# A change to a kernel

A Trainium2 kernel in Tile for eight cores. Each change is traced through the code before it is run; then its result is given, and at the end why.

## The inputs

From the reference program:

~~~python
D_MODEL = 1024
BATCH = 1
SEQ = 128
DEPTH = 2
DEC_BATCH = 1
DEC_SEQ = 512
PAST_LEN = 128
GRID_W = 64
SC_WIDTH = D_MODEL // 2
SC_KERNEL = 3
N_HEADS = 8
QK_DIM = 64
V_DIM = 2 * QK_DIM
ATTN_WIDTH = N_HEADS * V_DIM
CF_WIDTH = D_MODEL // 2
CF_KERNEL = 31
D_FF = 4 * D_MODEL
N_BRANCH = 3
Q_BLOCK = 128
ROPE_BASE = 10000.0
EPS = 1e-6
IN_SIZES = (SC_WIDTH, SC_WIDTH, SC_WIDTH,
            N_HEADS * 2 * QK_DIM, N_HEADS * 2 * QK_DIM, ATTN_WIDTH,
            2 * CF_WIDTH, D_MODEL, D_MODEL, D_MODEL)
IN_COLS = 3 * SC_WIDTH + 2 * N_HEADS * 2 * QK_DIM + ATTN_WIDTH + 2 * CF_WIDTH + N_BRANCH * D_MODEL
kernel_name = "hybrid_diff_flow_gated_branches_step"
_drawn_inputs = setup_float32
def setup_float32(seed: int = 0) -> dict:
    key = jax.random.key(0)
    ks = jax.random.split(key, 40)
    def nrm(i, shape, scale):
        return jax.random.normal(ks[i], shape, jnp.float32) * scale
    def gain(i, shape):
        return 1.0 + 0.05 * jax.random.normal(ks[i], shape, jnp.float32)
    D, L = D_MODEL, DEPTH
    return {
        "x_prompt": nrm(0, (BATCH, SEQ, D), 1.0),
        "x_sample": nrm(1, (DEC_BATCH, DEC_SEQ, D), 1.0),
        "cache_k": nrm(2, (DEC_BATCH, L, PAST_LEN, N_HEADS, 2, QK_DIM), 1.0),
        "cache_v": nrm(3, (DEC_BATCH, L, PAST_LEN, N_HEADS, V_DIM), 1.0),
        "c": nrm(4, (DEC_BATCH, D), 1.0),
        "c_ctx": nrm(5, (D,), 1.0),
        "w_mod": nrm(6, (L, D, 6 * D), 0.5 * D ** -0.5),
        "b_mod": nrm(7, (L, 6 * D), 0.02),
        "g_pre_mix": gain(8, (L, D)),
        "g_post_mix": gain(9, (L, D)),
        "g_pre_mlp": gain(10, (L, D)),
        "g_post_mlp": gain(11, (L, D)),
        "w_in": nrm(12, (L, D, IN_COLS), D ** -0.5),
        "sc_conv_w": nrm(13, (L, SC_KERNEL, SC_WIDTH), SC_KERNEL ** -0.5),
        "sc_w_out": nrm(14, (L, SC_WIDTH, D), SC_WIDTH ** -0.5),
        "lam_q1": nrm(15, (L, QK_DIM), 0.1),
        "lam_k1": nrm(16, (L, QK_DIM), 0.1),
        "lam_q2": nrm(17, (L, QK_DIM), 0.1),
        "lam_k2": nrm(18, (L, QK_DIM), 0.1),
        "subln_g": gain(19, (L, V_DIM)),
        "attn_w_out": nrm(20, (L, ATTN_WIDTH, D), ATTN_WIDTH ** -0.5),
        "cf_conv_w": nrm(21, (L, CF_KERNEL, CF_WIDTH), CF_KERNEL ** -0.5),
        "cf_conv_b": nrm(22, (L, CF_WIDTH), 0.02),
        "cf_ln_g": gain(23, (L, CF_WIDTH)),
        "cf_ln_b": nrm(24, (L, CF_WIDTH), 0.02),
        "cf_w_out": nrm(25, (L, CF_WIDTH, D), CF_WIDTH ** -0.5),
        "cf_b_out": nrm(26, (L, D), 0.02),
        "w_o": nrm(27, (L, D, D), D ** -0.5),
        "w_ff1": nrm(28, (L, D, D_FF), D ** -0.5),
        "w_ff2": nrm(29, (L, D_FF, D), D_FF ** -0.5),
    }
def setup_float32(seed=0):
    import zlib
    import numpy as np
    out = dict(_drawn_inputs(seed))
    spreads = {}
    factors = {'g_post_mlp': 3.016,
     'lam_q1': 7.766,
     'lam_k1': 8.0,
     'lam_q2': 26.003,
     'lam_k2': 6.938,
     'subln_g': 24.623,
     'cf_conv_b': 8.0,
     'cf_ln_g': 27.529,
     'cf_ln_b': 64.0,
     'cf_b_out': 47.271,
     'g_post_mix': 2.789}
    for name, (base, spread) in spreads.items():
        noise = np.random.default_rng([zlib.crc32(name.encode()), seed]).standard_normal(out[name].shape)
        drawn = base * np.exp(spread * noise) if base else spread * noise
        out[name] = __import__('jax').numpy.asarray(drawn.astype(out[name].dtype))
    for name, factor in factors.items():
        out[name] = (out[name] * factor).astype(out[name].dtype)
    return out
def setup_inputs():
    return {k: jnp.asarray(v).astype(jnp.bfloat16) for k, v in setup_float32(0).items()}
~~~

## The kernel

This version passes the check below. Parts that the changes do not touch are left out, as marked.

~~~python
import contextlib
import math
import ml_dtypes
import numpy as np
import concourse.bass as bass
from concourse import mybir
BF = mybir.dt.bfloat16
F32 = mybir.dt.float32
ACT = mybir.ActivationFunctionType
ALU = mybir.AluOpType
AX = mybir.AxisListType
ENG = mybir.EngineType
GROUPS = [list(range(8))]
EPS = 1e-6
def input_shard_spec():
    return {}
def _tables():
    pos = np.arange(512)
    row, col = pos // 64, pos % 64
    inv = 10000.0 ** (-np.arange(16, dtype=np.float64) / 16)
    cos = np.zeros((128, 512), np.float32)
    sin = np.zeros((128, 512), np.float32)
# ... lines 23 to 30 left out
    ident = np.eye(128, dtype=np.float32)
# ... lines 32 to 34 left out
def kernel(tc, ins, outs):
    with contextlib.ExitStack() as ctx:
        _body(tc, ins, outs, ctx)
def _body(tc, ins, outs, ctx):
# ... lines 39 to 44 left out
    ap_ = ctx.enter_context(tc.sbuf_pool(name="acts", bufs=1))
    sp = ctx.enter_context(tc.sbuf_pool(name="small", bufs=4))
# ... lines 47 to 49 left out
    def bank(b, name, dtype=F32):
        return pP.tile([128, 512 if dtype == F32 else 1024], dtype, name=name, tag=f"b{b}{dtype}", offset=2048 * b)
    def bank2(b, name):
        return pP.tile([128, 1024], F32, name=name, tag=f"bb{b}", offset=2048 * b)
    turn = {"f": 0, "n": 0}
    def psF(name, dtype=F32):
        if turn["n"] == 1:
            return bank(6, name, dtype)
        ring = (6, 7) if turn["n"] == 0 else (6, 0, 1, 2)
        turn["f"] = (turn["f"] + 1) % len(ring)
        return bank(ring[turn["f"]], name, dtype)
    def pair(b, name):
        return [bank(b, name), bank(b + 1, name)]
    def mm(out, lhsT, rhs, start, stop):
        return nc.tensor.matmul(out, lhsT=lhsT, rhs=rhs, start=start, stop=stop)
    def half(t, h):
        return t[h][:, 0:320].rearrange("p (d t) -> p d t", t=80)
    def after(dma, inst):
        tc.add_manual_dep(dma.ins, inst.ins.name, mybir.DependencyInfo(mybir.DependencyClass.Sync, mybir.DependencyReason.DATA), reason="pace the loads")
    cst = cp.tile([128, 1472], BF, name="cst")
    nc.sync.dma_start(out=cst[:, 0:448], in_=table[:, 0:448])
    ident, ident2, blk, perm = cst[:, 0:128], cst[:, 128:192], cst[:, 192:320], cst[:, 320:448]
    cosT, sinT = cst[:, 448:960], cst[:, 960:1472]
    vec = cp.tile([80, 128], BF, name="vec")
# ... lines 74 to 76 left out
    xo = ap_.tile([80, 1024], BF, name="xo")
    nc.sync.dma_start(out=xo[0:64, :], in_=ins["x_sample"][0][bass.ds(pid * 64, 64), :])
    nc.sync.dma_start(out=xo[64:80, :], in_=ins["x_prompt"][0][bass.ds(pid * 16, 16), :])
    wmA = wp_.tile([128, 8, 256], BF, name="wmA", tag="wattn")
    nc.sync.dma_start(out=wmA[:], in_=wm[0].rearrange("(k p) c -> p k c", p=128)[:, :, bass.ds(pid * 256, 256)])
    bm = cp.tile([96, 128], BF, name="bm")
# ... lines 83 to 85 left out
    lamv = cp.tile([1, 4, 128], BF, name="lamv")
    for i, n in enumerate(("lam_q1", "lam_k1", "lam_q2", "lam_k2")):
        g.dma_start(out=lamv[0:1, i, :], in_=ins[n].rearrange("(a l) d -> a (l d)", a=1))
    W = {}
    def kp(w):
        return w.rearrange("(k p) c -> p k c", p=128)
    def small_loads():
        for c0 in (0, 64):
            nc.sync.dma_start(out=sv[0:62, c0:c0 + 64], in_=ins["cf_conv_w"].rearrange("l t c -> (l t) c")[:, bass.ds(pid * 64, 64)])
            nc.sync.dma_start(out=sv[62:68, c0:c0 + 64], in_=ins["sc_conv_w"].rearrange("l t c -> (l t) c")[:, bass.ds(pid * 64, 64)])
            nc.sync.dma_start(out=sv[68:70, c0:c0 + 64], in_=ins["cf_conv_b"][:, bass.ds(pid * 64, 64)])
            nc.sync.dma_start(out=sv[70:86, c0:c0 + 64], in_=ins["cf_ln_g"].rearrange("l (r c) -> (l r) c", c=64))
            nc.sync.dma_start(out=sv[86:102, c0:c0 + 64], in_=ins["cf_ln_b"].rearrange("l (r c) -> (l r) c", c=64))
        nc.sync.dma_start(out=sv[102:104, :], in_=ins["subln_g"][:, :])
        nc.sync.dma_start(out=cfb[0:1, :, :], in_=ins["cf_b_out"].rearrange("(a l) d -> a l d", a=1))
        nc.sync.dma_start(out=cst[:, 448:1472], in_=table[:, 448:1472])
    def load_win(l, between=None):
        wi = kp(ins["w_in"][l])
        qkv = wp_.tile([128, 8, 3, 128], BF, name="wqkv")
        r = []
        for j, o in enumerate((1536, 2560, 3584)):
            r.append(nc.sync.dma_start(out=qkv[:, :, j, :], in_=wi[:, :, bass.ds(pid * 128 + o, 128)]))
            if j == 2 and between is not None:
                between()
        ct = wp_.tile([128, 8, 5, 64], BF, name="wct")
        for slot, off in ((3, 1024), (4, 5120), (1, 512), (2, 4608), (0, 0)):
            r.append(nc.sync.dma_start(out=ct[:, :, slot, :], in_=wi[:, :, bass.ds(pid * 64 + off, 64)]))
        gt = wp_.tile([128, 8, 384], BF, name="wgt")
        for i in range(3):
            r.append(nc.sync.dma_start(out=gt[:, :, i * 128:i * 128 + 128], in_=wi[:, :, bass.ds(pid * 128 + 5632 + i * 1024, 128)]))
        W["qkv"], W["ct"], W["gt"] = qkv, ct, gt
        return r
    def load_cache(l):
        ck = wp_.tile([128, 128], BF, name="ck")
        r = [nc.sync.dma_start(out=ck[:], in_=ins["cache_k"][0, l].rearrange("t h c d -> t (h c d)")[:, bass.ds(pid * 128, 128)])]
        vall = wp_.tile([128, 5, 128], BF, name="vall")
        r.append(nc.sync.dma_start(out=vall[:, 0, :], in_=ins["cache_v"][0, l].rearrange("t h e -> t (h e)")[:, bass.ds(pid * 128, 128)]))
        W["ck"], W["vall"] = ck, vall
        return r
    def load_mid(l):
        aw = wp_.tile([128, 8, 1024], BF, name="wattn")
        sc = wp_.tile([128, 4, 1024], BF, name="wsc")
        cf = wp_.tile([128, 4, 1024], BF, name="wcf")
        wo = wp_.tile([128, 8, 1024], BF, name="wo")
        r = [nc.sync.dma_start(out=aw[:], in_=kp(ins["attn_w_out"][l])),
             nc.sync.dma_start(out=sc[:], in_=kp(ins["sc_w_out"][l])),
             nc.sync.dma_start(out=cf[:], in_=kp(ins["cf_w_out"][l])),
             nc.sync.dma_start(out=wo[:], in_=kp(ins["w_o"][l]))]
        W["aw"], W["sc"], W["cf"], W["wo"] = aw, sc, cf, wo
        return r
    def load_ff(l):
        f1 = wp_.tile([128, 8, 512], BF, name="wff1")
        f2 = wp_.tile([128, 4, 1024], BF, name="wff2")
        r = [nc.sync.dma_start(out=f1[:], in_=kp(ins["w_ff1"][l])[:, :, bass.ds(pid * 512, 512)]),
             nc.sync.dma_start(out=f2[:], in_=kp(ins["w_ff2"][l][bass.ds(pid * 512, 512), :]))]
        W["f1"], W["f2"] = f1, f2
        return r
    def const(name, shape, val, dt=F32):
        t = cp.tile(shape, dt, name=name)
        v.memset(t[:], val)
        return t
    ones = const("ones", [128, 128], 1.0, BF)
    n1024 = const("n1024", [128, 1], 1.0 / 1024, BF)
    n512b = const("n512b", [128, 2], 0.0, BF)
    v.memset(n512b[0:64, 0:1], 1.0 / 512)
    v.memset(n512b[64:128, 1:2], 1.0 / 512)
    mhalf = const("mhalf", [128, 2], -0.5)
    ones32 = const("ones32", [128, 128], 1.0)
    warm_src = const("warm_src", [128, 512], 0.0, BF)
    cfs = cp.tile([128, 544], BF, name="cfs")
    cfp = cp.tile([128, 160], BF, name="cfp")
    scs = cp.tile([128, 516], BF, name="scs")
    scp = cp.tile([128, 132], BF, name="scp")
    sv = cp.tile([104, 128], BF, name="sv")
    cfb = cp.tile([128, 2, 1024], BF, name="cfb")
    for t in (cfs, cfp, scs, scp, sv, cfb):
        v.memset(t[:], 0.0)
    def warm(n, cols=512):
        t = psF("warm")
        for _ in range(n):
            mm(t[:, 0:cols], ones[:], warm_src[:, 0:cols], True, True)
    dum = sp.tile([128, 1], F32, name="dum")
    s.activation(dum[:], mhalf[:, 0:1], ACT.Tanh)
    pv = psF("pv", BF)
    nc.tensor.transpose(pv[:, 0:16], vec[0:16, :], ident[0:16, 0:16])
    cv = cp.tile([128, 16], F32, name="cv")
    v.tensor_copy(cv[:], pv[:, 0:16])
    cth = cp.tile([128, 16], F32, name="cth")
    s.activation(cth[:], cv[:], ACT.Tanh, scale=0.5)
    cT = cp.tile([128, 2, 8], BF, name="cT")
    csil = cp.tile([128, 16], F32, name="csil")
    v.scalar_tensor_tensor(csil[:], cth[:], 1.0, cv[:], ALU.add, ALU.mult)
    v.tensor_scalar(cT[:].rearrange("p a k -> p (a k)"), csil[:], 0.5, None, ALU.mult)
    def mod_mm(pm, w, t, t_out):
        for k in range(8):
            mm(pm[:, t_out * 2:t_out * 2 + 2], w[:, k, t * 128:t * 128 + 128], cT[:, :, k], k == 0, k == 7)
    def send(stream, ops, kind):
        res = []
        with tc.collective(replica_groups=GROUPS, shared_outs=[o for o, _, _ in ops], sems=len(ops), stream=stream) as cc:
            incs = []
            for i, (o, a, pat) in enumerate(ops):
                incs.append(cc.remote_dma_broadcast_einops(o, a, remote_sem=cc.sems[i], **{kind: pat}))
            for i, (o, a, pat) in enumerate(ops):
                res.append(cc.wait_inc(cc.sems[i], incs[i], acquire=[o]))
        return res
    xres = ap_.tile([128, 8, 80], F32, name="xres")
    for hf in range(2):
        pt = psF("pxr", BF)
        for k in range(4):
            nc.tensor.transpose(pt[:, k * 80:k * 80 + 80], xo[:, (hf * 4 + k) * 128:(hf * 4 + k) * 128 + 128], ident[0:80, 0:80])
        v.tensor_copy(xres[:, hf * 4:hf * 4 + 4, :].rearrange("p k t -> p (k t)"), pt[:, 0:320])
    pv = psF("pv2", BF)
    nc.tensor.transpose(pv[:, 0:80], vec[:], ident[0:80, 0:80])
    vT = cp.tile([128, 80], F32, name="vT")
    v.tensor_copy(vT[:], pv[:, 0:80])
    pm = psF("pmA")
    for t in range(2):
        mod_mm(pm, wmA, t, t)
    mownA = ap_.tile([128, 4], F32, name="mownA")
    mown_i = v.tensor_copy(mownA[:], pm[:, 0:4])
    pb = psF("pb", BF)
    nc.tensor.transpose(pb[:, 0:96], bm[:], ident[0:96, 0:96])
    bT = cp.tile([128, 2, 48], F32, name="bT")
    v.tensor_copy(bT[:].rearrange("p l k -> p (l k)"), pb[:, 0:96])
    mallA = ap_.tile([128, 8, 4], F32, name="mallA")
    send("m", [(mallA[:], mownA[:], "R p f -> S p R f")], "repeat")
    sqt = ap_.tile([128, 8, 80], BF, name="sqt")
    def stat_mm(pr, k0, k1):
        for k in range(k0, k1):
            mm(pr[0:80, 0:1], sqt[:, k, :], n1024[:], k == 0, k == 7)
    def rstd_a(pr, eps):
        va = sp.tile([80, 1], F32, name="va")
        v.tensor_scalar(va[:], pr[0:80, 0:1], eps, None, ALU.add)
        return va
    def rstd_b(pr, va):
        rs = sp.tile([80, 1], BF, name="rs")
        g.tensor_tensor(rs[:], va[:], mhalf[0:80, 0:1], ALU.pow)
        mm(pr[:, 128:208], rs[:].broadcast_to([80, 128]), ident[0:80, 0:80], True, True)
        rb = sp.tile([128, 80], BF, name="rb")
        s.activation(rb[:], pr[:, 128:208], ACT.Copy)
        return rb
    def bc(rb):
        return rb[:].unsqueeze(1).broadcast_to([128, 4, 80])
    def post_norm_add(pt, gain, eps, ready=None, out=None):
        pg = ap_.tile([128, 8, 80], BF, name="pg")
        pr = psF("pr")
        for h in range(2):
            if ready is not None:
                ready(h)
            hs = slice(h * 4, h * 4 + 4)
            s.activation(sqt[:, hs], half(pt, h), ACT.Square)
            stat_mm(pr, h * 4, h * 4 + 4)
        for h in range(2):
            hs = slice(h * 4, h * 4 + 4)
            if h == 1:
                va = rstd_a(pr, eps)
                warm(2)
            v.tensor_tensor(pg[:, hs], half(pt, h), gain[:, hs], ALU.mult)
        rb = rstd_b(pr, va)
        warm(3)
        for h in range(2):
            hs = slice(h * 4, h * 4 + 4)
            v.tensor_tensor(pg[:, hs], pg[:, hs], bc(rb), ALU.mult)
        for h in range(2):
            hs = slice(h * 4, h * 4 + 4)
            v.tensor_tensor((xres if out is None else out)[:, hs], xres[:, hs], pg[:, hs], ALU.add)
    def pre_norm(S, H):
        pr = psF("pr2")
        xS = ap_.tile([128, 8, 80], BF, name="xS")
        for h in range(2):
            hs = slice(h * 4, h * 4 + 4)
            s.activation(sqt[:, hs], xres[:, hs], ACT.Square)
            stat_mm(pr, h * 4, h * 4 + 4)
        rb = None
        if S is not None:
            for h in range(2):
                hs = slice(h * 4, h * 4 + 4)
                v.tensor_tensor(xS[:, hs], xres[:, hs], S[:, hs], ALU.mult)
        va = rstd_a(pr, EPS)
        if S is not None:
            warm(2)
        rb = rstd_b(pr, va)
        if S is not None:
            warm(6)
        return rb, xS
    def pre_out(rb, xS, H):
        out = []
        for h in range(2):
            hs = slice(h * 4, h * 4 + 4)
            ho = ap_.tile([128, 4, 80], BF, name="hown", tag=f"hown{h}")
            v.tensor_tensor(xS[:, hs], xS[:, hs], bc(rb), ALU.mult)
            i = v.tensor_tensor(ho[:], xS[:, hs], H[:, hs], ALU.add)
            out += [ho[:, 0:2, :], ho[:, 2:4, :]]
        return out, i
    def gather_h(hown, tag):
        hh = [ap_.tile([128, 2, 8, 2, 80], BF, name=f"{tag}{i}") for i in range(2)]
        send("h", [(hh[i // 2][:, i % 2], hown[i], "R p k j -> S p R k j") for i in range(4)], "repeat")
        return lambda k: hh[k // 4][:, (k % 4) // 2, :, k % 2, :]
    rb0, xS0 = pre_norm(None, None)
    MOD = [cp.tile([128, 48, 2], F32, name=f"mod{l}") for l in range(2)]
    DER = [cp.tile([128, 4, 8, 2], F32, name=f"der{l}") for l in range(2)]
    def bias_mod(eng, l, a, b, src):
        eng.tensor_tensor(MOD[l][:, a:b, :].rearrange("p (r t) c -> p r t c", r=8), src,
                          bT[:, l, a:b].rearrange("p (r t) -> p r t", r=8).unsqueeze(3).broadcast_to([128, 8, (b - a) // 8, 2]), ALU.add)
    def derive(eng, l, i):
        b, add = ((1, 1.0), (2, 0.0), (4, 1.0), (5, 0.0))[i]
        gv = vT[:, 16 + i * 16 + l * 8:16 + i * 16 + l * 8 + 8].unsqueeze(2).broadcast_to([128, 8, 2])
        eng.scalar_tensor_tensor(DER[l][:, i, :, :], MOD[l][:, b * 8:b * 8 + 8, :], add, gv, ALU.add, ALU.mult)
    EXP = {}
    def expand(eng, l, n, dep=None):
        m, d = MOD[l], DER[l]
        src = {"S1": d[:, 0], "G1": d[:, 1], "S2": d[:, 2], "G2": d[:, 3], "H1": m[:, 0:8], "H2": m[:, 24:32]}[n]
        t = ap_.tile([128, 8, 80], BF, name=f"x{n}", tag=f"x{n}")
        for j0, j1, c in ((0, 64, 0), (64, 80, 1)):
            o, a = t[:, :, j0:j1], src[:, :, c:c + 1].broadcast_to([128, 8, j1 - j0])
            i = eng.tensor_copy(o, a)
            if dep is not None:
                after(i, dep)
        EXP[n] = t
    bias_mod(v, 0, 0, 16, mallA[:].rearrange("p r (t c) -> p r t c", c=2))
    derive(v, 0, 0)
    expand(v, 0, "S1")
    expand(g, 0, "H1")
    for h in range(2):
        hs = slice(h * 4, h * 4 + 4)
        v.tensor_tensor(xS0[:, hs], xres[:, hs], EXP["S1"][:, hs], ALU.mult)
    hown, hown_i = pre_out(rb0, xS0, EXP["H1"])
    hh = gather_h(hown, "h")
    first_loads = load_win(0, lambda: small_loads())
    first_loads += load_cache(0)
# ... lines 316 to 320 left out
    for i, (pool, tag) in enumerate(((ap_, "h20"), (ap_, "h21"), (wp_, "kva0"), (wp_, "kva1"), (wp_, "wmx"))):
        t = pool.tile([128, 8, 256], BF, name=f"wmB{i}", tag=tag)
        off = pid * 512 + 2048 + i * 256 if i < 2 else pid * 768 + (i - 2) * 256
        after(nc.sync.dma_start(out=t[:], in_=kp(wm[0 if i < 2 else 1])[:, :, bass.ds(off, 256)]), hown_i)
        wmB.append(t)
    mid_loads = load_mid(0)
    CW, SW, LNG, LNB, SUBG, CVB = [], [], [], [], [], []
    nlam = cp.tile([128, 2], F32, name="nlam")
    svT = cp.tile([128, 104], F32, name="svT")
    def setup_layer(l, dep=None):
        def dp(i):
            if dep is not None:
                after(i, dep)
        wpt = cp.tile([128, 32], BF, name=f"wpt{l}")
        dp(g.memset(wpt[:], 0.0))
        dp(g.tensor_scalar(wpt[64:128, 1:32], svT[64:128, l * 31:l * 31 + 31], 0.5, None, ALU.mult))
        dp(g.tensor_scalar(wpt[0:64, 0:31], svT[0:64, l * 31:l * 31 + 31], 0.5, None, ALU.mult))
        cw = cp.tile([128, 32, 64], BF, name=f"cw{l}")
        dp(g.tensor_tensor(cw[:], ident2.unsqueeze(1).broadcast_to([128, 32, 64]), wpt[:].unsqueeze(2).broadcast_to([128, 32, 64]), ALU.mult))
        CW.append(cw)
        sw = cp.tile([128, 2, 2, 64], BF, name=f"sw{l}")
        dp(g.memset(sw[:], 0.0))
        b0 = 62 + l * 3
        for (rows, i, b, tap) in ((64, 0, 0, 0), (0, 1, 0, 1), (64, 1, 0, 2), (0, 0, 1, 0), (64, 0, 1, 1), (0, 1, 1, 2)):
            dp(g.tensor_scalar(sw[rows:rows + 64, i, b, :], ident2[rows:rows + 64, :], svT[rows:rows + 64, b0 + tap:b0 + tap + 1], None, ALU.mult))
        SW.append(sw)
        CVB.append(svT[:, 68 + l:69 + l])
        lg = cp.tile([128, 2, 8], F32, name=f"lg{l}")
        dp(g.tensor_scalar(lg[:, 0, :], svT[:, 70 + l * 8:78 + l * 8], 0.5, None, ALU.mult))
        dp(g.tensor_scalar(lg[:, 1, :], svT[:, 86 + l * 8:94 + l * 8], 0.5, None, ALU.mult))
        LNG.append(lg[:, 0, :])
        LNB.append(lg[:, 1, :])
        sg = cp.tile([128, 1], F32, name=f"sg{l}")
        dp(g.tensor_scalar(sg[:], svT[:, 102 + l:103 + l], 1.0 - (0.8 - 0.6 * math.exp(-0.3 * l)), None, ALU.mult))
        SUBG.append(sg)
    def setup_lam():
        lpr = cp.tile([1, 2, 2, 64], F32, name="lpr")
        for i in range(2):
            v.tensor_tensor(lpr[0:1, i].rearrange("p l d -> p (l d)"), lamv[0:1, 2 * i, :], lamv[0:1, 2 * i + 1, :], ALU.mult)
        lsm = cp.tile([1, 4], F32, name="lsm")
        v.tensor_reduce(lsm[:], lpr[:].rearrange("p i l d -> p (i l) d"), AX.X, ALU.add)
        lex = cp.tile([1, 4], F32, name="lex")
        s.activation(lex[:], lsm[:], ACT.Exp)
        lng_ = cp.tile([1, 2], F32, name="lneg")
        v.tensor_tensor(lng_[:], lex[0:1, 2:4], lex[0:1, 0:2], ALU.subtract)
        for l in range(2):
            v.tensor_scalar(lng_[0:1, l:l + 1], lng_[0:1, l:l + 1], -(0.8 - 0.6 * math.exp(-0.3 * l)), None, ALU.add)
        pl = psF("pl")
        mm(pl[:, 0:2], ones32[0:1, :], lng_[:], True, True)
        v.tensor_copy(nlam[:], pl[:, 0:2])
    def setup_vectors():
        pv2 = psF("pv3", BF)
        nc.tensor.transpose(pv2[:, 0:104], sv[:], ident[0:104, 0:104])
        v.tensor_copy(svT[:], pv2[:, 0:104])
    kvout = [ap_.tile([128, 2, 128], BF, name=f"kvout{l}") for l in range(2)]
    kva = [None, None]
    for l in range(2):
        qkv, ct, gt, vall, ck = W["qkv"], W["ct"], W["gt"], W["vall"], W["ck"]
        sndY = ap_.tile([128, 8, 80], BF, name="sndY")
        sndO = ap_.tile([128, 8, 80], BF, name="sndO")
        sndG = [ap_.tile([128, 8, 80], BF, name=f"sndG{i}") for i in range(3)]
        rcvY = ap_.tile([128, 8, 80], BF, name="rcvY")
        rcvO = ap_.tile([128, 8, 80], BF, name="rcvO")
        rcvG = [ap_.tile([128, 8, 80], BF, name=f"rcvG{i}") for i in range(3)]
        def pmm(dst, lhs, k, smp):
            j0, j1 = (0, 64) if smp else (64, 80)
            return mm(dst.rearrange("p (r j) -> p r j", r=8), lhs, hh(k)[:, :, j0:j1], k == 0, k == 7)
        pq = [pair(2 * j, n) for j, n in enumerate(("pq", "pk", "pvv"))]
        def qkv_part(j, k0, k1):
            for k in range(k0, k1):
                i = pmm(pq[j][0][:, 0:512], qkv[:, k, j, :], k, True)
            for k in range(k0, k1):
                pmm(pq[j][1][:, 0:128], qkv[:, k, j, :], k, False)
            return i
        for j in range(3):
            qkv_part(j, 0, 2)
        qT = ap_.tile([128, 640], BF, name="qT")
        kT = ap_.tile([128, 768], BF, name="kT")
        raw = [ap_.tile([128, 512], BF, name=f"raw{j}") for j in range(2)]
        rdst = ((qT, 0, 512, 0.125), (kT, 128, 640, 1.0))
        def rope_a(j):
            dst, so, po, sc = rdst[j]
            s.activation(raw[j][:], pq[j][0][:, 0:512], ACT.Copy, scale=sc)
            s.activation(dst[:, po:po + 128], pq[j][1][:, 0:128], ACT.Copy, scale=sc)
        def rope_b(j):
            dst, so, po, sc = rdst[j]
            pw = psF("pw")
            mm(pw[:, 0:512], perm, raw[j][:], True, True)
            t1 = ap_.tile([128, 512], BF, name="rt1")
            t2 = ap_.tile([128, 512], BF, name="rt2")
            v.tensor_tensor(t1[:], raw[j][:], cosT, ALU.mult)
            v.tensor_tensor(t2[:], pw[:, 0:512], sinT, ALU.mult)
            v.tensor_tensor(dst[:, so:so + 512], t1[:], t2[:], ALU.add)
        if l == 0:
            setup_lam()
        last_qkv = qkv_part(0, 2, 8)
        rope_a(0)
        qkv_part(1, 2, 8)
        rope_a(1)
        rope_b(0)
        qkv_part(2, 2, 8)
        if l == 0:
            setup_vectors()
            setup_layer(0)
        vT_ = ap_.tile([128, 640], BF, name="vTs")
        s.activation(vT_[:, 0:512], pq[2][0][:, 0:512], ACT.Copy)
        s.activation(vT_[:, 512:640], pq[2][1][:, 0:128], ACT.Copy)
        rope_b(1)
        if l == 1:
            mid_loads = load_mid(1)
            for d in mid_loads[:3]:
                after(d, last_qkv)
            for n in ("G1", "S2", "H2", "G2"):
                expand(g, 1, n, last_qkv)
        xt = ap_.tile([128, 640], BF, name="xt")
        bgs = ap_.tile([128, 8, 40], BF, name="bgs")
        def fill_gen():
            w4 = lambda k: ct[:, k, 3:5, :].rearrange("p a c -> p (a c)")
            w2 = lambda k: ct[:, k, 1:3, :].rearrange("p a c -> p (a c)")
            for (smp, a, b, fs, sc_) in ((True, 0, 512, cfs, scs), (False, 512, 640, cfp, scp)):
                n = b - a
                step = 2 if smp else 8
                pt = psF("pxz")
                for k in range(8):
                    pmm(pt[:, 0:n], w4(k), k, smp)
                    if k % step == step - 1 and k < 7:
                        yield
                s.activation(xt[64:128, a:b], pt[64:128, 0:n], ACT.Tanh, scale=0.5)
                s.activation(xt[0:64, a:b], pt[0:64, 0:n], ACT.Copy)
                yield
                pt1 = psF("pca") if smp or not turn["n"] else bank(5, "pca")
                for k in range(8):
                    pmm(pt1[:, 0:n], w2(k), k, smp)
                    if k % step == step - 1 and k < 7:
                        yield
                v.scalar_tensor_tensor(fs[64:128, 15:15 + n], xt[64:128, a:b], 1.0, pt1[64:128, 0:n], ALU.add, ALU.mult)
                v.tensor_tensor(sc_[0:64, 1:1 + n], xt[0:64, a:b], pt1[0:64, 0:n], ALU.mult)
                v.tensor_copy(fs[0:64, 14:14 + n], fs[64:128, 15:15 + n])
                g.tensor_copy(sc_[64:128, 0:n], sc_[0:64, 1:1 + n])
                yield
            pb_ = psF("pbg")
            for k in range(8):
                for b in range(2):
                    mm(pb_[b * 64:b * 64 + 64, 0:320].rearrange("p (r j) -> p r j", r=8), ct[:, k, 0, :],
                       hh(k).rearrange("p r (j two) -> p r j two", two=2)[:, :, :, 1 - b], k == 0, k == 7)
                if k % 2 == 1 and k < 7:
                    yield
            s.activation(bgs[:].rearrange("p r j -> p (r j)"), pb_[:, 0:320], ACT.Copy)
            yield
            pcv = psF("pcv")
# ... lines 471 to 490 left out
            if l == 0:
# ... lines 492 to 496 left out
                mownB = ap_.tile([128, 20], F32, name="mownB")
                after(mid_loads[3], v.tensor_copy(mownB[:], pm[:, 0:20]))
                mallB = ap_.tile([128, 8, 20], F32, name="mallB")
# ... lines 500 to 511 left out
            for t in (1, 0, 2):
                for hf in range(2):
                    pg = psF("pg")
                    for k in range(8):
                        mm(pg[:, 0:320].rearrange("p (r j) -> p r j", j=80), gt[:, k, t * 128:t * 128 + 128], hh(k)[:, hf * 4:hf * 4 + 4, :], k == 0, k == 7)
                        if k == 3:
                            yield
                    i = s.activation(sndG[t][:, hf * 4:hf * 4 + 4, :], pg[:, 0:320].rearrange("p (r j) -> p r j", j=80), ACT.Sigmoid)
                    state["gate"] = i
                    if hf:
# ... lines 522 to 525 left out
        def fill(n):
            for _ in range(n):
                if next(fg, "end") == "end":
                    return False
            return True
        fill(4)
        pt = bank(4, "pvt", BF)
        for i in range(5):
            nc.tensor.transpose(pt[:, i * 128:i * 128 + 128], vT_[:, i * 128:i * 128 + 128], ident)
        nc.tensor.transpose(pt[:, 640:768], kT[:, 640:768], ident)
        nc.tensor.transpose(pt[:, 768:896], ck[:], ident)
        v.tensor_copy(kT[:, 0:128], pt[:, 768:896])
        v.tensor_copy(vall[:, 1:5, :].rearrange("p a e -> p (a e)"), pt[:, 0:512])
        s.activation(kvout[l][:, 1, :], pt[:, 512:640], ACT.Copy)
        s.activation(kvout[l][:, 0, :], pt[:, 640:768], ACT.Copy)
        PB = {}
        aT = ap_.tile([128, 5, 4, 128], BF, name="aT", tag="five")
        aTp = ap_.tile([128, 128], BF, name="aTp")
        on = ap_.tile([128, 5, 128], BF, name="on")
        exD = {}
        def scores(i, c):
            tiles = []
            if True:
                r0 = c * 64
                t = bank2(2 * c, "pS")
                if i < 4:
                    q0 = i * 128
                    mm(t[:, 0:512], qT[r0:r0 + 64, q0:q0 + 128], kT[r0:r0 + 64, 0:512], True, True)
                    mm(t[:, 512:640], qT[r0:r0 + 64, q0:q0 + 128], kT[r0:r0 + 64, 512:640], True, True)
                else:
                    mm(t[:, 0:128], qT[r0:r0 + 64, 512:640], kT[r0:r0 + 64, 640:768], True, True)
                nk = 640 if i < 4 else 128
                nm = sp.tile([128, 1], F32, name="nm")
                v.tensor_reduce(nm[:], t[:, 0:nk], AX.X, ALU.max, negate=True)
                tiles.append((t, nm, nk))
            return tiles
        def expo(i, c, tiles):
            t, nm, nk = tiles[c]
            e = ap_.tile([128, 640], BF, name="ex", tag=f"ex{i % 2}{c}")
            sm = sp.tile([128, 1], F32, name="sm")
            s.activation(e[:, 0:nk], t[:, 0:nk], ACT.Exp, bias=nm[:], accum_out=sm[:])
            exD[i, c] = (e, sm)
        def scale(i, c):
            e, sm = exD[i, c]
            rc = sp.tile([128, 1], F32, name="rc")
            v.reciprocal(rc[:], sm[:])
            d = sp.tile([128, 128], BF, name="dg")
            if c == 0:
                v.tensor_scalar(d[:], ident, rc[:], None, ALU.mult)
            else:
                v.tensor_scalar(d[:], ident, rc[:], nlam[:, l:l + 1], ALU.mult, ALU.mult)
            exD[i, c] = (e, d)
        def combine(i):
# ... lines 579 to 591 left out
        PO = {}
        def avmm(i):
# ... lines 594 to 600 left out
            osq = sp.tile([128, 128], BF, name="osq")
            oss = sp.tile([128, 1], F32, name="oss")
            s.activation(osq[:], po, ACT.Square, accum_out=oss[:])
            oms = sp.tile([128, 1], F32, name="oms")
            v.tensor_scalar(oms[:], oss[:], 1.0 / 128, EPS, ALU.mult, ALU.add)
            ors = sp.tile([128, 1], F32, name="ors")
            g.tensor_tensor(ors[:], oms[:], mhalf[:, 0:1], ALU.pow)
            return po, ors
        def o_scale(i, po, ors):
            v.tensor_scalar(on[:, i, :], po, ors[:], None, ALU.mult)
        def o_out(i):
            pot = PO[i][:, 128:192].bitcast(BF)
            nc.tensor.transpose(pot, on[:, i, :], ident)
            if i < 4:
                v.tensor_scalar(sndO[:, 2 * i:2 * i + 2, 0:64], pot.rearrange("p (r j) -> p r j", r=2), SUBG[l][:], None, ALU.mult)
            else:
                v.tensor_scalar(sndO[:, :, 64:80], pot.rearrange("p (r j) -> p r j", r=8), SUBG[l][:], None, ALU.mult)
        zr, yr = rcvY[:, :, 0:40], rcvY[:, :, 40:80]
        zc = ap_.tile([128, 8, 40], F32, name="zc")
        zq = ap_.tile([128, 8, 40], BF, name="zq")
        yp = ap_.tile([128, 4, 80], BF, name="yp")
        zp = ap_.tile([128, 4, 80], BF, name="zp")
        zt = ap_.tile([128, 8, 40], BF, name="zt")
        def packed(t, par, b):
            return t[par * 64:par * 64 + 64, :, :].rearrange("p r (j two) -> p r j two", two=2)[:, :, :, 1 - b]
        def unpacked(t, par, b):
            return t[b * 64:b * 64 + 64].rearrange("p (r q) j -> p r q j", q=2)[:, :, par, :]
        def ln1():
            pz = state["pz"] = bank(3, "pz")
            for r in range(8):
                mm(pz[:, 0:40], blk, rcvY[:, r, 0:40], r == 0, r == 7)
            v.tensor_tensor(zc[:], zr, pz[:, 0:40].unsqueeze(1).broadcast_to([128, 8, 40]), ALU.subtract)
            s.activation(zq[:], zc[:], ACT.Square)
            for par in range(2):
                for b in range(2):
                    g.tensor_copy(packed(yp, par, b), unpacked(yr, par, b))
        def ln2():
# ... lines 638 to 640 left out
            zva = sp.tile([40, 2], F32, name="zva")
            v.tensor_scalar(zva[:], pz[0:40, 64:66], EPS, None, ALU.add)
            zrs = state["zrs"] = sp.tile([40, 2], BF, name="zrs")
# ... lines 644 to 649 left out
        def ln3():
            pz, zrs = state["pz"], state["zrs"]
            for b in range(2):
                mm(pz[b * 64:b * 64 + 64, 128:168], zrs[:, b:b + 1].broadcast_to([40, 64]), ident[0:40, 0:40], True, True)
            v.tensor_tensor(zc[:], zc[:], pz[:, 128:168].unsqueeze(1).broadcast_to([128, 8, 40]), ALU.mult)
            v.tensor_tensor(zc[:], zc[:], LNG[l].unsqueeze(2).broadcast_to([128, 8, 40]), ALU.mult)
            v.tensor_tensor(zc[:], zc[:], LNB[l].unsqueeze(2).broadcast_to([128, 8, 40]), ALU.add)
        def ln4():
            s.activation(zt[:], zc[:], ACT.Tanh)
            for par in range(2):
                for b in range(2):
                    v.scalar_tensor_tensor(packed(zp, par, b), unpacked(zt, par, b), 1.0, unpacked(zc, par, b), ALU.add, ALU.mult)
# ... lines 662 to 665 left out
        for n in range(7):
# ... lines 667 to 678 left out
            if n == 4:
                s.activation(dum[:], mhalf[:, 0:1], ACT.Sigmoid)
                turn["n"] = 2
            if n < 6:
# ... lines 683 to 697 left out
        ln2()
        fill(1)
        ln3()
        fill(2)
        ln4()
        while fill(1):
            pass
        for d in load_ff(l):
            after(d, state["gate"])
        aw, sc, cf, wo = W["aw"], W["sc"], W["cf"], W["wo"]
        ya, yb, yc = pair(0, "ya"), pair(2, "yb"), pair(4, "yc")
        mt = ap_.tile([128, 3, 8, 80], BF, name="mt")
        def gate(gi, y, h):
            hs = slice(h * 4, h * 4 + 4)
            if gi == 2:
                v.tensor_tensor(mt[:, gi, hs], rcvG[gi][:, hs, :], half(y, h), ALU.mult)
            else:
                s.activation(mt[:, gi, hs], half(y, h), ACT.Copy)
                v.tensor_tensor(mt[:, gi, hs], rcvG[gi][:, hs, :], mt[:, gi, hs], ALU.mult)
        for d in range(8):
            for k in range(8):
                first_b = mm(half(yb, d // 4)[:, d % 4, :], aw[:, k, d * 128:d * 128 + 128], rcvO[:, k, :], k == 0, k == 7)
        for d in range(8):
            for k in range(4):
                mm(half(ya, d // 4)[:, d % 4, :], sc[:, k, d * 128:d * 128 + 128], yp[:, k, :], k == 0, k == 3)
        for h in range(2):
            gate(1, yb, h)
        for h in range(2):
            gate(0, ya, h)
            hs = slice(h * 4, h * 4 + 4)
            v.tensor_tensor(mt[:, 1, hs], mt[:, 1, hs], mt[:, 0, hs], ALU.add)
        for d in range(8):
            mm(half(yc, d // 4)[:, d % 4, :], cfb[:, l, d * 128:d * 128 + 128], ones[:, 0:80], True, False)
            for k in range(4):
                mm(half(yc, d // 4)[:, d % 4, :], cf[:, k, d * 128:d * 128 + 128], zp[:, k, :], False, k == 3)
            if d % 4 == 3:
                h = d // 4
                hs = slice(h * 4, h * 4 + 4)
                gate(2, yc, h)
                v.tensor_tensor(mt[:, 2, hs], mt[:, 2, hs], mt[:, 1, hs], ALU.add)
        pw = pair(2, "pwo")
        for kk in range(2):
            for d in range(8):
                for k in range(kk * 4, kk * 4 + 4):
                    mm(half(pw, d // 4)[:, d % 4, :], wo[:, k, d * 128:d * 128 + 128], mt[:, 2, k, :], k == 0 and d % 4 == 0, k == 7 and d % 4 == 3)
        post_norm_add(pw, EXP["G1"], EPS)
        rb, xS = pre_norm(EXP["S2"], EXP["H2"])
        hown, _ = pre_out(rb, xS, EXP["H2"])
        h2a = gather_h(hown, "h2")
        kva[l] = wp_.tile([128, 8, 2, 128], BF, name=f"kva{l}")
        send("k", [(kva[l][:], kvout[l][:], "R p f e -> S p R f e")], "repeat")
        nc.sync.dma_start(out=nck[0, l].rearrange("t h c d -> t h (c d)"), in_=kva[l][:, :, 0, :])
        nc.sync.dma_start(out=ncv[0, l], in_=kva[l][:, :, 1, :])
        f1, f2 = W["f1"], W["f2"]
        ft = ap_.tile([128, 4, 8, 80], BF, name="ft", tag="five")
        for fp in range(2):
            pf = [pair(0, "pf"), pair(4, "pf")] if fp == 0 else [pair(2, "pf"), pair(0, "pf")]
            for kh in range(2):
                for fi in range(2):
                    for hf in range(2):
                        for k in ((0, 1) if kh == 0 else range(2, 8)):
                            f = fp * 2 + fi
                            i = mm(half(pf[fi], hf), f1[:, k, f * 128:f * 128 + 128], h2a(k)[:, hf * 4:hf * 4 + 4, :], k == 0, k == 7)
                        if kh == 1:
                            rl = ap_.tile([128, 4, 80], BF, name="rl", tag=f"rl{hf}")
                            s.activation(rl[:], half(pf[fi], hf), ACT.Relu)
                            v.tensor_tensor(ft[:, f, hf * 4:hf * 4 + 4, :], rl[:], rl[:], ALU.mult)
                if l == 0 and fp == 0 and kh == 1:
                    setup_layer(1, i)
                    for dm in load_win(1) + load_cache(1):
                        after(dm, i)
        fsnd2 = [ap_.tile([128, 2, 8, 2, 80], BF, name=f"fsnd{i}", tag=f"h2{i}") for i in range(2)]
        frcv2 = [ap_.tile([128, 2, 8, 2, 80], BF, name=f"frcv{i}", tag=f"h{i}") for i in range(2)]
        def pieces(t2):
            last = t2[1][:, 1].rearrange("p r d j -> p (r d j)").rearrange("p (d r j) -> p d r j", d=2, r=8)
            return [t2[0][:, 0], t2[0][:, 1], t2[1][:, 0], last[:, 0:1].rearrange("p d r j -> p r d j"), last[:, 1:2].rearrange("p d r j -> p r d j")]
        fsnd, frcv = pieces(fsnd2), pieces(frcv2)
        with tc.collective(replica_groups=GROUPS, shared_outs=frcv, sems=5, stream="f") as cc:
            incs = []
            for d in range(8):
                pf = pair((4, 2, 0)[d % 3], "pf2")
                for hf in range(2):
                    for k in range(4):
                        mm(half(pf, hf), f2[:, k, d * 128:d * 128 + 128], ft[:, k, hf * 4:hf * 4 + 4, :], k == 0, k == 3)
                    pc_ = d // 2 if d < 6 else d - 3
                    dst = fsnd[pc_][:, hf * 4:hf * 4 + 4, d % 2 if d < 6 else 0, :]
                    if hf:
                        s.activation(dst, half(pf, hf), ACT.Copy)
                    else:
                        v.tensor_copy(dst, half(pf, hf))
                if l == 0 and d == 3:
                    s.activation(dum[:], mhalf[:, 0:1], ACT.Exp)
                if d % 2 or d >= 6:
                    incs.append(cc.remote_dma_broadcast_einops(frcv[pc_], fsnd[pc_], remote_sem=cc.sems[pc_], rearrange="R p S d j -> S p R d j"))
            for i in range(5):
                cc.wait_inc(cc.sems[i], incs[i], acquire=[frcv[i]])
        pf = pair(4, "pfs")
        def reduce_piece(p):
            d0, n = ((0, 2), (2, 2), (4, 2), (6, 1), (7, 1))[p]
            for r in range(8):
                mm(half(pf, d0 // 4)[:, d0 % 4:d0 % 4 + n, :], ident, frcv[p][:, r], r == 0, r == 7)
        for i in range(3):
            reduce_piece(i)
        def reduce_half(h):
            if h == 1:
                reduce_piece(3)
                reduce_piece(4)
        xb = ap_.tile([128, 8, 80], BF, name="xb", tag="xS") if l else None
        post_norm_add(pf, EXP["G2"], EPS, ready=reduce_half, out=xb)
        if l == 0:
            rb, xS = pre_norm(EXP["S1"], EXP["H1"])
            hown, _ = pre_out(rb, xS, EXP["H1"])
            hh = gather_h(hown, "h")
    yo = ap_.tile([80, 2, 512], BF, name="yo", tag="xo")
    yall = [wp_.tile([80, 8, 512], BF, name=f"yall{h}", tag=("wattn", "wo")[h]) for h in range(2)]
    with tc.collective(replica_groups=GROUPS, shared_outs=[y[:] for y in yall], sems=2, stream="h") as cc:
        incs = []
        for h in range(2):
            pT = psF("pT", BF)
            for k in range(4):
                nc.tensor.transpose(pT[0:80, k * 128:k * 128 + 128], xb[:, h * 4 + k, :], ident)
            s.activation(yo[:, h, :], pT[0:80, 0:512], ACT.Copy)
            incs.append(cc.remote_dma_broadcast_einops(yall[h][:], yo[:, h, :], remote_sem=cc.sems[h], repeat="R p f -> S p R f"))
        for h in range(2):
            cc.wait_inc(cc.sems[h], incs[h], acquire=[yall[h][:]])
    for h in range(2):
        cs = slice(h * 512, h * 512 + 512)
        nc.sync.dma_start(out=y_s[0].rearrange("(r p) d -> p r d", p=64)[:, :, cs], in_=yall[h][0:64, :, :])
        nc.scalar.dma_start(out=y_p[0].rearrange("(r p) d -> p r d", p=16)[:, :, cs], in_=yall[h][64:80, :, :])
~~~

## The check

Each version is built for the chip and then run in the instruction-level simulator with its race detector on. The run must end, and the outputs must be finite and agree with the reference within bounds. A version can fail by a data race, a semaphore race, a deadlock, NaN or inf, wrong values, a read of memory that it has not written, or a refusal by the build. The simulator fills memory that was never written with NaN and refuses most reads of bytes that still belong to an earlier tile. Tile gives a tile its slot at its first write; tiles of one tag take their slots in the order in which the code first writes them, while other ready work may be reordered; a deadlock over slots is found when the kernel is built.

## Change 1, to the kernel above

~~~diff
--- before.py
+++ after.py
@@ -146,6 +146,7 @@
         return t
     ones = const("ones", [128, 128], 1.0, BF)
     n1024 = const("n1024", [128, 1], 1.0 / 1024, BF)
+    n512c = const("n512c", [128, 1], 1.0 / 512, BF)
     n512b = const("n512b", [128, 2], 0.0, BF)
     v.memset(n512b[0:64, 0:1], 1.0 / 512)
     v.memset(n512b[64:128, 1:2], 1.0 / 512)
@@ -161,7 +162,7 @@
     for t in (cfs, cfp, scs, scp, sv, cfb):
         v.memset(t[:], 0.0)
     def warm(n, cols=512):
-        t = psF("warm")
+        t = bank(0, "warm")
         for _ in range(n):
             mm(t[:, 0:cols], ones[:], warm_src[:, 0:cols], True, True)
     dum = sp.tile([128, 1], F32, name="dum")
@@ -227,7 +228,7 @@
     def bc(rb):
         return rb[:].unsqueeze(1).broadcast_to([128, 4, 80])
     def post_norm_add(pt, gain, eps, ready=None, out=None):
-        pg = ap_.tile([128, 8, 80], BF, name="pg")
+        pg = ap_.tile([128, 8, 80], BF, name="pg", tag="mt")
         pr = psF("pr")
         for h in range(2):
             if ready is not None:
@@ -277,6 +278,84 @@
             i = v.tensor_tensor(ho[:], xS[:, hs], H[:, hs], ALU.add)
             out += [ho[:, 0:2, :], ho[:, 2:4, :]]
         return out, i
+    pre = {}
+    def prep_sums():
+        xb = ap_.tile([128, 8, 80], BF, name="xbf")
+        sx = ap_.tile([128, 8, 80], BF, name="sxs", tag="xt")
+        v.tensor_copy(xb[:], xres[:])
+        s.activation(sx[:], xres[:], ACT.Square)
+        pre["xb"], pre["sx"] = xb, sx
+    def prep_mm(b):
+        pr = bank(b, "prA")
+        for k in range(8):
+            mm(pr[0:80, 0:1], pre["sx"][:, k, :], n1024[:], k == 0, k == 7)
+        ac = pre["ac"] = ap_.tile([80, 1], F32, name="ac")
+        v.tensor_scalar(ac[:], pr[0:80, 0:1], EPS, None, ALU.add)
+    def prep_fin(S):
+        xs = ap_.tile([128, 8, 80], BF, name="xs2", tag="xS")
+        v.tensor_tensor(xs[:], pre["xb"][:], S[:], ALU.mult)
+        pre["xs"] = xs
+    def double_norm(pt, gain, S, H, ready=None):
+        xb, xs, ac = pre["xb"], pre["xs"], pre["ac"]
+        pg = ap_.tile([128, 8, 80], BF, name="pg", tag="mt")
+        ps_ = ap_.tile([128, 8, 80], BF, name="ps_", tag="xt")
+        u = ap_.tile([128, 8, 80], BF, name="u", tag="vTs")
+        w = ap_.tile([128, 8, 80], BF, name="w", tag="on")
+        pr, prb = bank(6, "pr"), bank(7, "prb")
+        hs = [slice(0, 4), slice(4, 8)]
+        for h in range(2):
+            if ready is not None:
+                ready(h)
+            s.activation(sqt[:, hs[h]], half(pt, h), ACT.Square)
+            stat_mm(pr, h * 4, h * 4 + 4)
+            v.tensor_tensor(pg[:, hs[h]], half(pt, h), gain[:, hs[h]], ALU.mult)
+            if h == 0:
+                v.tensor_tensor(u[:, hs[h]], pg[:, hs[h]], xb[:, hs[h]], ALU.mult)
+        va = rstd_a(pr, EPS)
+        rs = sp.tile([80, 1], BF, name="rs")
+        g.tensor_tensor(rs[:], va[:], mhalf[0:80, 0:1], ALU.pow)
+        for h in range(2):
+            s.activation(w[:, hs[h]], pg[:, hs[h]], ACT.Square)
+        v.tensor_tensor(u[:, hs[1]], pg[:, hs[1]], xb[:, hs[1]], ALU.mult)
+        for k in range(8):
+            mm(prb[0:80, 0:1], u[:, k, :], n512c[:], k == 0, k == 7)
+        for k in range(8):
+            mm(prb[0:80, 1:2], w[:, k, :], n1024[:], k == 0, k == 7)
+        v.tensor_tensor(ps_[:, hs[0]], pg[:, hs[0]], S[:, hs[0]], ALU.mult)
+        bc2 = sp.tile([80, 2], F32, name="bc2")
+        v.tensor_copy(bc2[:], prb[0:80, 0:2])
+        v.tensor_tensor(ps_[:, hs[1]], pg[:, hs[1]], S[:, hs[1]], ALU.mult)
+        mm(pr[:, 128:208], rs[:].broadcast_to([80, 128]), ident[0:80, 0:80], True, True)
+        rb = sp.tile([128, 80], BF, name="rb")
+        s.activation(rb[:], pr[:, 128:208], ACT.Copy)
+        t1 = sp.tile([80, 1], F32, name="t1")
+        g.tensor_tensor(t1[:], bc2[:, 1:2], rs[:], ALU.mult)
+        g.tensor_tensor(t1[:], t1[:], bc2[:, 0:1], ALU.add)
+        g.tensor_tensor(t1[:], t1[:], rs[:], ALU.mult)
+        v.tensor_tensor(ps_[:, hs[0]], ps_[:, hs[0]], bc(rb), ALU.mult)
+        v.tensor_scalar(t1[:], t1[:], ac[:], EPS, ALU.add, ALU.max)
+        rs2 = sp.tile([80, 1], BF, name="rs2")
+        g.tensor_tensor(rs2[:], t1[:], mhalf[0:80, 0:1], ALU.pow)
+        warm(2)
+        mm(prb[:, 128:208], rs2[:].broadcast_to([80, 128]), ident[0:80, 0:80], True, True)
+        rb2 = sp.tile([128, 80], BF, name="rb2")
+        s.activation(rb2[:], prb[:, 128:208], ACT.Copy)
+        warm(6)
+        v.tensor_tensor(ps_[:, hs[1]], ps_[:, hs[1]], bc(rb), ALU.mult)
+        for h in range(2):
+            v.tensor_tensor(ps_[:, hs[h]], ps_[:, hs[h]], xs[:, hs[h]], ALU.add)
+        out = []
+        for h in range(2):
+            ho = ap_.tile([128, 4, 80], BF, name="hown", tag=f"hown{h}")
+            v.tensor_tensor(ps_[:, hs[h]], ps_[:, hs[h]], bc(rb2), ALU.mult)
+            v.tensor_tensor(ho[:], ps_[:, hs[h]], H[:, hs[h]], ALU.add)
+            out += [ho[:, 0:2, :], ho[:, 2:4, :]]
+        pre["upd"] = (pg, rb)
+        return out
+    def update_x():
+        pg, rb = pre["upd"]
+        v.tensor_tensor(pg[:], pg[:], rb[:].unsqueeze(1).broadcast_to([128, 8, 80]), ALU.mult)
+        v.tensor_tensor(xres[:], xres[:], pg[:], ALU.add)
     def gather_h(hown, tag):
         hh = [ap_.tile([128, 2, 8, 2, 80], BF, name=f"{tag}{i}") for i in range(2)]
         send("h", [(hh[i // 2][:, i % 2], hown[i], "R p k j -> S p R k j") for i in range(4)], "repeat")
@@ -372,6 +451,7 @@
         pv2 = psF("pv3", BF)
         nc.tensor.transpose(pv2[:, 0:104], sv[:], ident[0:104, 0:104])
         v.tensor_copy(svT[:], pv2[:, 0:104])
+    prep_sums()
     kvout = [ap_.tile([128, 2, 128], BF, name=f"kvout{l}") for l in range(2)]
     kva = [None, None]
     for l in range(2):
@@ -413,6 +493,7 @@
             v.tensor_tensor(dst[:, so:so + 512], t1[:], t2[:], ALU.add)
         if l == 0:
             setup_lam()
+        prep_mm(7)
         last_qkv = qkv_part(0, 2, 8)
         rope_a(0)
         qkv_part(1, 2, 8)
@@ -422,7 +503,7 @@
         if l == 0:
             setup_vectors()
             setup_layer(0)
-        vT_ = ap_.tile([128, 640], BF, name="vTs")
+        vT_ = ap_.tile([128, 640], BF, name="vTs", tag="vTs")
         s.activation(vT_[:, 0:512], pq[2][0][:, 0:512], ACT.Copy)
         s.activation(vT_[:, 512:640], pq[2][1][:, 0:128], ACT.Copy)
         rope_b(1)
@@ -432,7 +513,7 @@
                 after(d, last_qkv)
             for n in ("G1", "S2", "H2", "G2"):
                 expand(g, 1, n, last_qkv)
-        xt = ap_.tile([128, 640], BF, name="xt")
+        xt = ap_.tile([128, 640], BF, name="xt", tag="xt")
         bgs = ap_.tile([128, 8, 40], BF, name="bgs")
         def fill_gen():
             w4 = lambda k: ct[:, k, 3:5, :].rearrange("p a c -> p (a c)")
@@ -541,7 +622,7 @@
         PB = {}
         aT = ap_.tile([128, 5, 4, 128], BF, name="aT", tag="five")
         aTp = ap_.tile([128, 128], BF, name="aTp")
-        on = ap_.tile([128, 5, 128], BF, name="on")
+        on = ap_.tile([128, 5, 128], BF, name="on", tag="on")
         exD = {}
         def scores(i, c):
             tiles = []
@@ -704,9 +785,10 @@
             pass
         for d in load_ff(l):
             after(d, state["gate"])
+        prep_fin(EXP["S2"])
         aw, sc, cf, wo = W["aw"], W["sc"], W["cf"], W["wo"]
         ya, yb, yc = pair(0, "ya"), pair(2, "yb"), pair(4, "yc")
-        mt = ap_.tile([128, 3, 8, 80], BF, name="mt")
+        mt = ap_.tile([128, 3, 8, 80], BF, name="mt", tag="mt")
         def gate(gi, y, h):
             hs = slice(h * 4, h * 4 + 4)
             if gi == 2:
@@ -740,10 +822,11 @@
             for d in range(8):
                 for k in range(kk * 4, kk * 4 + 4):
                     mm(half(pw, d // 4)[:, d % 4, :], wo[:, k, d * 128:d * 128 + 128], mt[:, 2, k, :], k == 0 and d % 4 == 0, k == 7 and d % 4 == 3)
-        post_norm_add(pw, EXP["G1"], EPS)
-        rb, xS = pre_norm(EXP["S2"], EXP["H2"])
-        hown, _ = pre_out(rb, xS, EXP["H2"])
+        hown = double_norm(pw, EXP["G1"], EXP["S2"], EXP["H2"])
         h2a = gather_h(hown, "h2")
+        update_x()
+        if l == 0:
+            prep_sums()
         kva[l] = wp_.tile([128, 8, 2, 128], BF, name=f"kva{l}")
         send("k", [(kva[l][:], kvout[l][:], "R p f e -> S p R f e")], "repeat")
         nc.sync.dma_start(out=nck[0, l].rearrange("t h c d -> t h (c d)"), in_=kva[l][:, :, 0, :])
@@ -762,6 +845,10 @@
                             rl = ap_.tile([128, 4, 80], BF, name="rl", tag=f"rl{hf}")
                             s.activation(rl[:], half(pf[fi], hf), ACT.Relu)
                             v.tensor_tensor(ft[:, f, hf * 4:hf * 4 + 4, :], rl[:], rl[:], ALU.mult)
+                if l == 0 and fp == 1 and kh == 0:
+                    prep_mm(6)
+                if l == 0 and fp == 1 and kh == 1:
+                    prep_fin(EXP["S1"])
                 if l == 0 and fp == 0 and kh == 1:
                     setup_layer(1, i)
                     for dm in load_win(1) + load_cache(1):
@@ -803,11 +890,13 @@
                 reduce_piece(3)
                 reduce_piece(4)
         xb = ap_.tile([128, 8, 80], BF, name="xb", tag="xS") if l else None
-        post_norm_add(pf, EXP["G2"], EPS, ready=reduce_half, out=xb)
         if l == 0:
-            rb, xS = pre_norm(EXP["S1"], EXP["H1"])
-            hown, _ = pre_out(rb, xS, EXP["H1"])
+            hown = double_norm(pf, EXP["G2"], EXP["S1"], EXP["H1"], ready=reduce_half)
             hh = gather_h(hown, "h")
+            update_x()
+            prep_sums()
+        else:
+            post_norm_add(pf, EXP["G2"], EPS, ready=reduce_half, out=xb)
     yo = ap_.tile([80, 2, 512], BF, name="yo", tag="xo")
     yall = [wp_.tile([80, 8, 512], BF, name=f"yall{h}", tag=("wattn", "wo")[h]) for h in range(2)]
     with tc.collective(replica_groups=GROUPS, shared_outs=[y[:] for y in yall], sems=2, stream="h") as cc:
~~~

### Trace

1. The diff, in order.
 - Adds `n512c`, a [128, 1] constant of 1/512.
 - Moves `warm` from `psF` to `bank(0, "warm")`.
 - Gives `pg` in `post_norm_add` the tag `mt`.
 - Adds `prep_sums` (tiles `xbf`; `sxs` on tag `xt`), `prep_mm` (PSUM bank 6 or 7, tile `ac`) and `prep_fin` (`xs2` on tag `xS`).
 - Adds `double_norm`: `pg`/`ps_`/`u`/`w` on tags `mt`/`xt`/`vTs`/`on`, banks 6 and 7, and small tiles `bc2`, `t1`, `rs2`, `rb2`.
 - Adds `update_x`, which rewrites `xres`.
 - Calls: `prep_sums` before the loop; `prep_mm(7)` after `qkv_part(j, 0, 2)`; `prep_fin(S2)` before the projections; `double_norm` and `update_x` after `wo`; for l = 0 also `prep_sums`, `prep_mm(6)` and `prep_fin(S1)` around the feed-forward.
 - At the end of l = 0, `double_norm` replaces `post_norm_add`, `pre_norm` and `pre_out`; at l = 1 `post_norm_add` stays.
 - Explicit tags on `vTs`, `xt`, `on`, `mt` repeat their names.

2. Is the algebra right? With P = pt·gain and r = rstd(pt), the new stream is x + P·r. Its mean square is mean(x²) + 2r·mean(xP) + r²·mean(P²). `u` holds P·x and is summed with 1/512 = 2/1024; `w` holds P² and is summed with 1/1024. `t1` becomes w·r, then + u, then ·r, which is r²·mean(P²) + 2r·mean(xP). `ac` is mean(x²) + EPS, and `ALU.add, ALU.max` adds it and clamps at EPS, so the power −0.5 has a positive input. The output is (P·S·r + x·S)·r2 + H, equal to the old xnew·S·r2 + H. The formula holds, with EPS counted once.

3. Does each stage use the matching x? Call 1 of `prep_sums` copies the initial `xres`. At l = 0, `prep_mm(7)` and `prep_fin(S2)` use it, and `double_norm` reads `xb`, `xs`, `ac`. Then `update_x` sets `xres` to xres + pg·rb, and `prep_sums` call 2 follows that line, so `prep_mm(6)`, `prep_fin(S1)` and the end of l = 0 use the mid-layer x. Call 3 follows the second `update_x`; l = 1's `prep_mm(7)` and `prep_fin(S2)` use it. After l = 1's middle, `update_x` runs with no new sums, and the remaining consumer is `post_norm_add`, which reads `xres` itself. No stale x.

4. Is `EXP["S1"]` layer 1's when read early? `prep_fin(EXP["S1"])` at `fp == 1 and kh == 1` reads it before the old place. The printed code has no `expand` between the feed-forward and the old `pre_norm(EXP["S1"], ...)`; the layer-1 expansion that the passing version needs is therefore in lines left out further up, all ahead of the feed-forward. `EXP["S2"]` in l = 0 is likewise made in left-out lines, and `prep_fin(EXP["S2"])` comes after `while fill(1)` has drained the generator. For l = 1 it is printed: `for n in ("G1", "S2", "H2", "G2"): expand(g, 1, n, last_qkv)`.

5. Can the shared tags close a cycle, with one slot in `acts`?
 - `xt`: sx(1), read by `prep_mm(7)`; xt(l=0), written and read in the fill, drained before the projections; ps_(mid), last read by the `ho` add; sx(2), read by `prep_mm(6)`; ps_(end); sx(3), read by l = 1's `prep_mm(7)`, which precedes `fill(4)`; xt(l=1); ps_. Each earlier tile's readers stand before the next first write.
 - `mt`: mt's last readers are the `wo` matmuls, and `pg` is computed from their result `pw`; `pg` is released by `update_x`, before the next `pg` or `mt`.
 - `vTs`: `u` starts after the transposes of `vT_`; l = 1's `vT_` starts after the second `u` has been multiplied into `prb`.
 - `on`: `w` follows the `o_out` transposes.
 - `xS`: xS0, xs2(S2), xs2(S1), xs2(S2), then the final `xb`; each is consumed by a `double_norm` (xS0 by `pre_out`) before the next.
 - `xbf` and `ac`: three tiles each, each finished with before its successor.
 The order runs forward throughout, with no cycle.

6. Do the PSUM groups survive? In `pr`, `stat_mm` k = 0 starts column 0; k = 4..7 continue after `reduce_piece(3)` and `(4)`, which write banks 4 and 5. The warm matmuls are in bank 0 and come later. So no start flag clears bank 6 between the halves. In `prb`, u's k = 0 starts column 0 and its k = 7 ends it; only then does w's k = 0 start column 1. The Trainium skill's PSUM page states that a first matmul clears bits, not data, so the finished column 0 stays. `bc2` copies columns 0:2 once both groups are written. Columns 128:208 are single start/stop matmuls.

7. Does `bank(0)` for warm meet live data? In mid-layer, bank 0 last held `ya`, evacuated by `gate(0, ya, h)`; `pw` is in banks 2 and 3. At the end, bank 0 last held `pf2` for d = 5 ((4,2,0)[2] = 0), copied before its sends; `pfs` is in 4 and 5. Could `post_norm_add` get `pr` from `psF` in bank 0 too, since the `turn["n"] == 2` ring contains it? Then warm's tile has to wait for `pr`'s release. Nothing reads the warm tile, and `rstd_b`'s matmul does not depend on it, so that is delay, not a dependency cycle. The resets of `turn` are left out.

8. Are banks 6 and 7 free? At `prep_mm(7)` in l = 0 the `pq` pairs take 0 to 5; `pl`, if it landed in 7, is done with after the copy into `nlam`. In the feed-forward, pairs 0, 4, 2, 0 leave 6 alone, and its last user was `pr`, read into `rb`. `double_norm` takes 6 and 7 after attention's tiles are spent; `pw` (2, 3) and `pfs` (4, 5) are elsewhere. Conflicts between engines within a tile are ordered by Tile's bank tracking.

9. Are the operands legal? GpSimd touches `va`, `mhalf`, `bc2`, `rs`, `t1`, `rs2`, all SBUF; `bc2` exists to bring the sums out of PSUM. Vector products with `half(pt, h)` have one PSUM input each. `tensor_scalar` takes one [80, 1] fp32 pointer and one immediate. Matmul outputs are [80, 1] and [128, 80] fp32 with bf16 operands. All start at partition 0, so the two-quadrant warning does not apply.

10. Lifetimes in `small` (4 slots): `rb` is held from its copy to `update_x`, with no four further `rb` tiles between; `rb2`, `rs2`, `t1`, `bc2` are used inside one call. Space: `xbf` (1280 bytes) replaces the old `pg`; ps_, u, w are 1280 bytes like the tags they join; `rb2` adds 640 plus small tiles. Growth is small.

11. Accuracy: `u`, `w`, `xb` and `xs` are bf16, but sums over 1024 elements accumulate in fp32, and the residual itself stays fp32 through `update_x`. The extra roundings are of the kind that `xS` and `pg` already carry.

12. Weighing: no certain fault appears. The riskiest new access is the early read of `xb`, `xs` and `ac` against the updated residual, closed by `update_x()` preceding each `prep_sums()`. The residual doubts are bf16 tolerance and the left-out lines around `turn` and `warm`. The forecast is a pass.

Verdict before the run: it passes the check (chance of passing: 82 in 100).

### Result

The version passed the check.

## Why change 1 passed

A near version deadlocked:

~~~text
concourse.bass_interp.DeadlockException: Deadlock detected!
Tile pw_418 (needed by I-419, InstMatmult from kernel.py::64) is waiting for a slot of tag 'b7dt.float32' of pool 'ps' (bufs=1); all of that tag's slots are held by prA_381.
If the tiles on a line above must be live at the same time, raise bufs= for their tag or give some of them another tag.
If tiles on the same bytes must be live at the same time, give one of them other bytes, for example with offset= or a larger ring window.
Core 0, ins I-326, InstDMACopy from kernel.py::133 deadlocked waiting for instruction I-924, InstTensorCopy from kernel.py::580 to complete in instruction I-326
[cut]
~~~

From that version to this one:

~~~diff
--- before.py
+++ after.py
@@ -290,11 +290,10 @@
         for k in range(8):
             mm(pr[0:80, 0:1], pre["sx"][:, k, :], n1024[:], k == 0, k == 7)
-        pre["pr"] = pr
+        ac = pre["ac"] = ap_.tile([80, 1], F32, name="ac")
+        v.tensor_scalar(ac[:], pr[0:80, 0:1], EPS, None, ALU.add)
     def prep_fin(S):
-        ac = sp.tile([80, 1], F32, name="ac")
-        v.tensor_scalar(ac[:], pre["pr"][0:80, 0:1], EPS, None, ALU.add)
         xs = ap_.tile([128, 8, 80], BF, name="xs2", tag="xS")
         v.tensor_tensor(xs[:], pre["xb"][:], S[:], ALU.mult)
-        pre["ac"], pre["xs"] = ac, xs
+        pre["xs"] = xs
     def double_norm(pt, gain, S, H, ready=None):
         xb, xs, ac = pre["xb"], pre["xs"], pre["ac"]
~~~

`prep_mm(7)` opens `prA` in bank 7, tag `b7dt.float32`, one slot. Just afterwards `rope_b` takes its `pw` from `psF`; with `turn["n"] == 0` that ring is `(6, 7)`, so a `pw` can need bank 7. A tile keeps its slot until its last reader has run, so `prA` must be drained before then. The line that does it is `v.tensor_scalar(ac[:], pr[0:80, 0:1], EPS, None, ALU.add)`, inside `prep_mm` right behind the eight matmuls, with the result in an SBUF tile `ac` that can live until `double_norm`.

In the near version the same read stood in `prep_fin`, called only after `load_ff(l)`. Its message names the pair: `pw_418` waits for the tag's slot, "held by prA_381". The matmul into `pw` cannot start, and `rope_b`'s later work, on which the attention before `prep_fin` rests, cannot finish. The reader of `prA` stands behind all that on the Vector engine; that it could not be moved ahead is likely, since the message prints only part of the cycle. The single-slot rule comes from the message (`bufs=1`).

The other two uses are drained the same way: `prep_mm(6)` and the `prep_mm(7)` of l = 1.

On a chip. No chip run of this version is shown, and a pass in the simulator leaves that open.

The trace in hindsight. The pass was forecast without its main reason. Step 8 asks only whether bank 7 is free when `prA` arrives, not who needs it next; `pw` of `rope_b` and the `ac` read are missing.

Step 12's "riskiest new access is the early read of `xb`, `xs` and `ac`" is false: by the near run it is `prA`'s hold on bank 7.

Step 7's "that is delay, not a dependency cycle" is unsupported. With `pr` in bank 0, `warm(2)` precedes, on the tensor engine, the `rstd_b` matmul that `pr`'s release needs, and the near run shows that a slot wait can deadlock. The pass settles that doubt for this version.

Steps 4 and 7 rested on left-out lines (layer-1 `S1`, resets of `turn`). The bf16 doubt of step 12 is settled for the check's bounds. Step 6 has `reduce_piece(3)` and `(4)` write banks 4 and 5; with `d0` of 6 and 7 both write bank 5 alone, and the step's conclusion about bank 6 stands.

To carry over. When a change opens a PSUM tile in a bank that a ring also hands out, find its last reader and the next tile in that bank, of whatever tag, in code order; the read must come before work that needs the next tile, unless it can be moved ahead of that work.
